# A change to a kernel

A Trainium2 kernel in raw Bass. Each change is traced through the code before it is run; then its result is given, and at the end why.

## The inputs

From the reference program:

~~~python
D_MODEL = 1024
BATCH = 1
SEQ = 1024
DEPTH = 1
DEC_BATCH = 8
DEC_SEQ = 16
PAST_LEN = 1024
CHUNK = 64
A_PAST_CHUNKS = 8
A_BAND = A_PAST_CHUNKS + 1
A_REACH = A_PAST_CHUNKS * CHUNK
N_HEADS_A = 8
HEAD_DIM_A = 64
WIDTH_A = N_HEADS_A * HEAD_DIM_A
REL_CLIP = 128
N_HEADS_B = 4
HEAD_DIM_B = 128
WIDTH_B = N_HEADS_B * HEAD_DIM_B
CONV_W = 4
B_CONV_DIM = 3 * WIDTH_B
N_HEADS_X = 4
HEAD_DIM_X = D_MODEL // N_HEADS_X
N_MEM = 256
D_FF = 2816
EPS = 1e-6
OFF_A = 0
OFF_B = OFF_A + 3 * WIDTH_A
OFF_Z = OFF_B + B_CONV_DIM
OFF_BETA = OFF_Z + WIDTH_B
OFF_DECAY = OFF_BETA + N_HEADS_B
OFF_GATE = OFF_DECAY + N_HEADS_B
N_IN = OFF_GATE + 2 * D_MODEL
kernel_name = 'hybrid_stream_band_attn_gated_delta_step'
~~~

The reference program's inputs, by name, type and shape:

~~~text
x_prompt: float32 [1, 1024, 1024]
x_sample: float32 [8, 16, 1024]
cache_a_k: float32 [1, 8, 512, 8, 64]
cache_a_v: float32 [1, 8, 512, 8, 64]
state_b_conv: float32 [1, 8, 3, 1536]
state_b_s: float32 [1, 8, 4, 128, 128]
cache_mem_k: float32 [1, 8, 256, 4, 256]
cache_mem_v: float32 [1, 8, 256, 4, 256]
mem_prompt: float32 [1, 256, 1024]
ffn1_norm: float32 [1, 1024]
ffn1_w_gate: float32 [1, 1024, 2816]
ffn1_w_up: float32 [1, 1024, 2816]
ffn1_w_down: float32 [1, 2816, 1024]
mix_norm: float32 [1, 1024]
w_in: float32 [1, 1024, 5640]
a_rel_bias: float32 [1, 8, 257]
b_conv_w: float32 [1, 4, 1536]
b_a_log: float32 [1, 4]
b_dt_bias: float32 [1, 4]
b_out_norm: float32 [1, 128]
w_branch_a: float32 [1, 512, 1024]
w_branch_b: float32 [1, 512, 1024]
w_mix_out: float32 [1, 1024, 1024]
xattn_norm: float32 [1, 1024]
mem_norm: float32 [1, 1024]
xattn_wq: float32 [1, 1024, 1024]
xattn_wk: float32 [1, 1024, 1024]
xattn_wv: float32 [1, 1024, 1024]
xattn_wo: float32 [1, 1024, 1024]
ffn2_norm: float32 [1, 1024]
ffn2_w_gate: float32 [1, 1024, 2816]
ffn2_w_up: float32 [1, 1024, 2816]
ffn2_w_down: float32 [1, 2816, 1024]
final_norm: float32 [1024]
~~~

## The kernel

This version passes the check below. Parts that the changes do not touch are left out, as marked.

~~~python
from contextlib import ExitStack
import numpy as np
import concourse.bass as bass
from concourse import mybir
F32 = mybir.dt.float32
F32R = mybir.dt.float32r
ALU = mybir.AluOpType
ACT = mybir.ActivationFunctionType
AX_X = mybir.AxisListType.X
P = 128
D = 1024
KD = D // P
SEQ = 1024
DB, DS = 8, 16
T = SEQ + DB * DS
NT_TILES = T // P
THIRD = T // 3
FF = 2816
NFF = FF // P
HA, DHA, REACH, REL = 8, 64, 512, 128
HB, DHB, CW = 4, 128, 4
HX, DHX, NMEM = 4, 256, 256
WIN = REACH + P
# ... lines 24 to 29 left out
RING = 3
NPS = 4
class Counter:
    def __init__(self, nc, ctx, name):
        self.sem = ctx.enter_context(nc.semaphore(name))
        self.base = 0
        self.at_stage = []
    def at(self, k):
        return self.base + k
# ... lines 39 to 42 left out
def sharing(j, turn):
    return [u for u in range(turn) if slot(u, turn) == slot(j, turn)]
def last_use(j, turn):
    same = sharing(j, turn)
    at = same.index(j)
    return (0, same[at - 1]) if at else (1, same[-1])
def load_units(sp, k, first, turns, turn, at_turn=None, then=None, apart=0):
    def one(i, j):
# ... lines 51 to 53 left out
        sp.dma_start(k.w_raw[slot(j, turn)][:, :], k.units[k.host_unit(k.phase, i, first, j)])\
            .then_inc(k.raw_landed[slot(j, turn)].sem, 16)
# ... lines 56 to 73 left out
    k.ahead = units_ahead(k)
    for j in range(k.ahead):
        users = sharing(j, turn) or [turn - 1]
        sp.wait_ge(k.unit_split.sem, k.unit_split.at(turn * (turns - 1) + users[-1] + 1))
# ... lines 78 to 84 stand in the diff
        s, same = slot(j, turn), sharing(j, turn)
        back, last = last_use(j, turn)
        if not (isinstance(i, int) and i < back):
            used = first if isinstance(i, int) else jobs
            pool.wait_ge(k.dense_done.sem, k.dense_done.at(jobs[-1] * i + (used[last] - jobs[-1] * back)))
        elif left:
            pool.wait_ge(k.dense_done.sem, k.dense_done.at(left[s]))
        pool.wait_ge(k.raw_landed[s].sem, k.raw_landed[s].at(16 * len(same) * i + 16 * (same.index(j) + 1)))
        pool.tensor_tensor(k.w_hi[s][:, :], k.w_raw[s][:, :], k.zero[:, 0:1].to_broadcast([P, D]), ALU.add)\
            .then_inc(k.unit_hi.sem, 1)
        pool.wait_ge(k.unit_hi.sem, k.unit_hi.at(turn * i + (j + 1)))
        pool.tensor_tensor(k.w_lo[s][:, :], k.w_raw[s][:, :], k.w_hi[s][:, :].bitcast(F32),
                           ALU.subtract).then_inc(k.unit_split.sem, 1)
# ... lines 98 to 117 stand in the diff
        if part == 1 and between:
            between()
        for i, (wh, wl, xh, xl) in enumerate(tiles):
            mm = pe.matmul(out, wl if part == 2 else wh, (xl if part == 1 else xh)[:, n0:n1],
# ... lines 122 to 126 left out
    for sig in (k.unit_hi, k.unit_split):
# ... lines 128 to 130 left out
class Stage:
    def __init__(self, k, sync, gpsimd, tensor, scalar, vector):
        self.k, self.number, self.phase, self.first_unit = k, len(k.stages), k.phase, k.next_unit
        self.sync, self.gpsimd, self.tensor, self.scalar, self.vector = sync, gpsimd, tensor, scalar, vector
        for c in k.counters:
            c.at_stage.append(c.base)
        k.stages.append(self)
    def enter(self):
        k = self.k
        for c in k.counters:
# ... lines 141 to 147 stand in the diff
        @block.sync
        def _(sp):
            for s in stages:
                s.enter().sync(sp)
        @block.gpsimd
        def _(pool):
# ... lines 154 to 156 left out
        def _(pe):
# ... lines 158 to 160 left out
        def _(act):
# ... lines 162 to 164 left out
        def _(dve):
            for s in stages:
                s.enter().vector(dve)
class Filler:
    PIECES = 3 * KD
    def __init__(self, main, units, plan, ahead=0, period=None, shift=0, slots=None):
        self.main, self.units, self.plan, self.ahead = main, units, plan, ahead
        self.period, self.shift, self.slots = period or main + units, shift, slots
        self.count = 3 * units
        assert sum(plan) == self.count * self.PIECES, sum(plan)
    def jobs(self):
        return tuple(3 * (u + 1) for u in range(self.main + self.units))
    def products(self, k, pe, i, place, xh, xl):
        turn, per_turn = self.period, 3 * self.period
        slots = self.slots or [slot(u, turn) for u in range(turn)]
        first = sum(self.plan[:place])
        for m in range(first, first + self.plan[place]):
            g, r = 3 * self.main + m // self.PIECES, m % self.PIECES
            u, n, part, c = g // 3, g % 3, r // KD, r % KD
            if r == 0:
                if n == 0:
                    pe.wait_ge(k.unit_split.sem, k.unit_split.at(turn * i + (turn * self.ahead + self.shift + u + 1)))
                pe.wait_ge(k.evacuated.sem, k.evacuated.at(per_turn * i + (per_turn * self.ahead + 3 * self.shift + max(g + 1, 2))))
            w = (k.w_lo if part == 2 else k.w_hi)[slots[u]]
            mm = pe.matmul(k.ps[g % 2][:, 0:THIRD], w[:, c * P:(c + 1) * P],
                           (xl if part == 1 else xh)[:, c, n * THIRD:(n + 1) * THIRD], start=(r == 0),
                           stop=(r == self.PIECES - 1))
            if r == self.PIECES - 1:
                mm.then_inc(k.dense_done.sem, 1)
    def finished(self, place, places=1):
# ... lines 195 to 202 stand in the diff
    hid = nc.alloc_sbuf_tensor_at(name + "_hid", [P, 2, THIRD], F32, offset=work + 20 * T)
    JOBS = 36
# ... lines 205 to 218 stand in the diff
    def tensor(pe):
        def turn(i):
            order = order_of(i)
            for g, (u, n) in enumerate(order):
                if n == 0:
                    pe.wait_ge(k.unit_split.sem, k.unit_split.at(6 * i + (u + 1)))
# ... lines 225 to 228 left out
                if g < NPS:
                    pe.wait_ge(k.x_added.sem, k.x_added.at(24 * i + (g + 1)))
                else:
                    u0, n0 = order[g - NPS]
                    if u0 % 2 == 0:
                        pe.wait_ge(k.gate_ready.sem, k.gate_ready.at(6 * i + (gates_of(i).index((u0 // 2, n0)) + 1)))
                    else:
                        pe.wait_ge(k.gate_used.sem, k.gate_used.at(6 * i + (u0 // 2 * 3 + n0 + 1 + 3)))
# ... lines 237 to 246 stand in the diff
            pe.wait_ge(k.unit_split.sem, k.unit_split.at(6 * i + 6))
            for n in range(3):
                pe.wait_ge(k.h_ready.sem, k.h_ready.at(6 * i + (3 + n + 1)))
                for d in range(KD):
                    if g >= 12 + NPS:
                        pe.wait_ge(k.x_added.sem, k.x_added.at(24 * i + (g - 12 + 1)))
# ... lines 253 to 256 left out
                    tiles = [(k.w_hi[1 + c][:, d * P:(d + 1) * P], k.w_lo[1 + c][:, d * P:(d + 1) * P],
                              h_hi[:, c, :], h_lo[:, c, :]) for c in range(2)]
# ... lines 259 to 274 stand in the diff
            for c, n in gates or gates_of(i):
                g = at[2 * c, n]
                act.wait_ge(k.dense_done.sem, k.dense_done.at(JOBS * i + (g + 1)))
                act.wait_ge(k.gate_used.sem, k.gate_used.at(6 * i + (3 * c + n + 1)))
# ... lines 279 to 288 stand in the diff
            norm.gather(act, 2)
            norm.root(act, 2)
            turn(0, gates_of(0)[0:2])
            norm.upper(act, 2)
        if bias_rows:
            act.wait_ge(k.unit_split.sem, k.unit_split.at(3))
# ... lines 295 to 315 left out
    def vector(dve):
        def hidden(i, first, last):
            at = {un: g for g, un in enumerate(order_of(i))}
            for c in range(2):
                for n in range(3):
# ... lines 321 to 324 left out
                    cols = slice(n * THIRD, (n + 1) * THIRD)
                    dve.wait_ge(k.dense_done.sem, k.dense_done.at(JOBS * i + (g + 1)))
                    dve.wait_ge(k.gate_ready.sem, k.gate_ready.at(6 * i + (gates_of(i).index((c, n)) + 1)))
                    up = k.ps[g % NPS][:, 0:THIRD]
                    dve.tensor_tensor(hid[:, j % 2, :], up, gate[:, n, :], ALU.mult).then_inc(k.hid_made.sem, 1)
# ... lines 330 to 333 left out
                    dve.tensor_tensor(h_lo[:, c, cols], hid[:, j % 2, :], h_hi[:, c, cols].bitcast(F32),
                                      ALU.subtract).then_inc(k.h_ready.sem, 1)
        def turn(i, first=0):
            hidden(i, first, 6)
            g = 12
            for n in range(3):
                for d in range(KD):
                    dve.wait_ge(k.dense_done.sem, k.dense_done.at(JOBS * i + (g + 1)))
                    xs = x[:, d, n * THIRD:(n + 1) * THIRD]
# ... lines 343 to 366 stand in the diff
        sig.base += 6 * turns
    return stage
class NormSignals:
    def __init__(self, k, name):
        self.nsq, self.ntotal = k.counter(name + "_squared"), k.counter(name + "_total")
        self.nparts, self.ngathered = k.counter(name + "_parts"), k.counter(name + "_gathered")
        self.nln, self.nrinv = k.counter(name + "_ln"), k.counter(name + "_rinv")
        self.nscaled, self.nhi = k.counter(name + "_scaled"), k.counter(name + "_upper")
        self.nsplit = [k.counter(f"{name}_lower{h}") for h in range(2)]
        self.nout = [k.counter(f"{name}_stored{b}") for b in range(2)]
class Norm:
    def __init__(self, nc, k, signals, name, x, gains, hi, lo, work, width, cols, squares_at,
                 rinv_at=None, out=None, kept=None):
        self.k, self.s, self.x, self.gains, self.hi, self.lo, self.out = k, signals, x, gains, hi, lo, out
        self.nb, self.width = width // cols, cols
        self.tmp = nc.alloc_sbuf_tensor_at(name + "_tmp", [P, 2, KD, cols], F32, offset=work)
        self.rinv = nc.alloc_sbuf_tensor_at(name + "_rinv", [P, 2, cols], F32,
                                            offset=work + 8 * KD * cols if rinv_at is None else rinv_at)
        self.squares = nc.alloc_sbuf_tensor_at(name + "_squares", [P, KD, (kept or self.nb) * cols], F32, offset=squares_at)
        self.kept = kept or self.nb
    def cols(self, n):
        return slice(n * self.width, (n + 1) * self.width)
    def square_cols(self, n):
        return self.cols(n % self.kept)
    def square(self, act, n, halves=(0, 1)):
        s = self.s
        for h in halves:
# ... lines 394 to 403 stand in the diff
                           start=(c < 4), stop=(c >= 4), tile_position=(0, r))
        mm.then_inc(s.nparts.sem, 1)
    def total(self, pe, n):
        k, s = self.k, self.s
        pe.wait_ge(s.ngathered.sem, s.ngathered.at(n + 1))
        pe.matmul(k.ps[4 + n][:, 0:self.width], k.ones[:, :], self.rinv[:, n % 2, :], start=True, stop=True)\
            .then_inc(s.ntotal.sem, 1)
    def gather(self, act, n):
        k, s = self.k, self.s
        act.wait_ge(s.nparts.sem, s.nparts.at(n + 1))
        if n >= 2:
            act.wait_ge(s.nscaled.sem, s.nscaled.at(2 * (n - 1)))
        act.activation(self.rinv[:, n % 2, :], k.ps[4 + n][:, 0:self.width], ACT.Copy).then_inc(s.ngathered.sem, 1)
    def root(self, act, n):
        k, s = self.k, self.s
        act.wait_ge(s.ntotal.sem, s.ntotal.at(n + 1))
        r = self.rinv[:, n % 2, :]
        act.activation(r, k.ps[4 + n][:, 0:self.width], ACT.Ln, bias=k.eps[:, 0:1], scale=1.0 / (32 * D))\
            .then_inc(s.nln.sem, 1)
        act.wait_ge(s.nln.sem, s.nln.at(n + 1))
        act.activation(r, r, ACT.Exp, scale=-0.5).then_inc(s.nrinv.sem, 1)
    def scale(self, dve, n):
        s, b = self.s, n % 2
        if n >= 2 and self.out is None:
            dve.wait_ge(s.nsplit[0].sem, s.nsplit[0].at(n - 1))
            dve.wait_ge(s.nsplit[1].sem, s.nsplit[1].at(n - 1))
        elif n >= 2:
            dve.wait_ge(s.nout[b].sem, s.nout[b].at(32 * (n // 2)))
        for c in range(KD):
            self.scale_chunk(dve, n, c)
    def scale_chunk(self, dve, n, c):
        s, b = self.s, n % 2
        if c == 0:
            dve.wait_ge(s.nrinv.sem, s.nrinv.at(n + 1))
        mm = dve.scalar_tensor_tensor(out=self.tmp[:, b, c, :], in0=self.x[:, c, self.cols(n)],
                                      scalar=self.gains[:, c:c + 1], in1=self.rinv[:, b, :], op0=ALU.mult, op1=ALU.mult)
        if c % 4 == 3:
            mm.then_inc(s.nscaled.sem, 1)
    def upper(self, act, n, halves=(0, 1)):
        s = self.s
        for h in halves:
            c = slice(4 * h, 4 * h + 4)
            act.wait_ge(s.nscaled.sem, s.nscaled.at(2 * n + h + 1))
            act.activation(self.hi[:, c, self.cols(n)], self.tmp[:, n % 2, c, :], ACT.Copy).then_inc(s.nhi.sem, 1)
# ... lines 448 to 454 left out
    def tensor(self, pe):
        for n in range(self.nb):
            self.sums(pe, n)
            self.total(pe, n)
    def lower_both(self, dve, n):
        self.lower(dve, n, 0)
        self.lower(dve, n, 1)
# ... lines 462 to 473 left out
    def vector(self, dve, both=False):
        for n in range(self.nb):
            self.scale(dve, n)
            if self.out is None:
                self.lower(dve, n, 0)
                if both:
                    self.lower(dve, n, 1)
# ... lines 481 to 483 left out
    def done(self):
        s, nb = self.s, self.nb
        for sig, n in ((s.nsq, 2), (s.nparts, 1), (s.ngathered, 1), (s.ntotal, 1), (s.nln, 1), (s.nrinv, 1), (s.nscaled, 2)):
# ... lines 487 to 493 left out
def last_norm_phase(nc, k, norm):
    def sync(sp):
        for n in range(norm.nb):
            for h in range(2):
                c = slice(4 * h, 4 * h + 4)
                sp.wait_ge(norm.s.nscaled.sem, norm.s.nscaled.at(2 * n + h + 1))
                sp.dma_start(norm.out[:, c, norm.cols(n)], norm.tmp[:, n % 2, c]).then_inc(norm.s.nout[n % 2].sem, 16)
        for b in range(2):
            sp.wait_ge(norm.s.nout[b].sem, norm.s.nout[b].at(32 * len(range(b, norm.nb, 2))))
    def gpsimd(_):
        pass
    def tensor(pe):
        norm.sums(pe, 2)
        norm.total(pe, 2)
    def scalar(act):
        act.wait_ge(k.x_added.sem, k.x_added.at(NPS))
        norm.square(act, 2, (1,))
        norm.gather(act, 2)
        norm.root(act, 2)
    def vector(dve):
        norm.scale(dve, 1)
        norm.scale(dve, 2)
# ... lines 516 to 526 stand in the diff
        self.eps = nc.alloc_sbuf_tensor_at("eps", [P, 1], F32, offset=at + 1024)
        self.zero = nc.alloc_sbuf_tensor_at("zero", [P, 1], F32, offset=at + 1056)
        self.gains = nc.alloc_sbuf_tensor_at("gains", [P, 6 * KD], F32, offset=at + 1088)
        at += 1088 + 6 * KD * 4
        self.w_raw = [nc.alloc_sbuf_tensor_at(f"w_raw{s}", [P, D], F32, offset=at + 4096 * s) for s in range(RING)]
        self.w_hi = [nc.alloc_sbuf_tensor_at(f"w_hi{s}", [P, D], F32R, offset=at + 4096 * (RING + s))
                     for s in range(RING)]
        self.w_lo = [nc.alloc_sbuf_tensor_at(f"w_lo{s}", [P, D], F32R, offset=at + 4096 * (2 * RING + s))
                     for s in range(RING)]
# ... lines 536 to 538 left out
        self.raw_landed = [self.counter(f"raw_landed{s}") for s in range(RING)]
        self.unit_hi, self.unit_split = self.counter("unit_hi"), self.counter("unit_split")
        self.dense_done, self.evacuated = self.counter("dense_done"), self.counter("evacuated", 2)
        self.gate_ready, self.gate_used = self.counter("gate_ready"), self.counter("gate_used", 3)
        self.hid_made, self.h_ready = self.counter("hid_made"), self.counter("h_ready")
        self.x_added = self.counter("x_added", NPS)
        self.norm = [NormSignals(self, f"norm{b}") for b in range(2)]
        self.merged_hi, self.merged_split = self.counter("merged_hi"), self.counter("merged_split")
        self.x_loaded = self.counter("x_loaded")
        self.loaded = self.counter("loaded")
# ... lines 549 to 609 left out
        self.x_landed = [self.counter(f"x_landed{c}") for c in range(KD)]
# ... lines 611 to 626 left out
        self.b_loaded = self.counter("b_loaded")
        self.kv_done, self.s_out, self.yb_stored = (self.counter("kv_done", 1), self.counter("s_out", 48),
# ... lines 629 to 642 stand in the diff
        s = Counter(self.nc, self.ctx, name)
        self.counters.append(s)
# ... lines 645 to 647 left out
class BiasRows:
    def __init__(self, nc, k, work):
        self.k, self.far = k, NBIAS - (2 * REL + 1)
        self.rows = nc.alloc_sbuf_tensor_at("bias_rows", [P, HA, NBIAS], F32, offset=work)
# ... lines 652 to 654 left out
    def spread(self, dve):
        dve.wait_ge(self.k.table_loaded.sem, self.k.table_loaded.at(16))
        dve.tensor_copy(self.rows[:, :, 0:self.far], self.rows[:, :, self.far:self.far + 1]
                        .to_broadcast([P, HA, self.far])).then_inc(self.k.rows_made.sem, 1)
# ... lines 659 to 664 left out
class FirstHead:
    def __init__(self, nc, k, work):
        self.k, self.pad = k, nc.alloc_sbuf_tensor_at("b_pad", [P, 3, T], F32, offset=work)
# ... lines 668 to 679 left out
def attention_phase(nc, k, norm, decay, head, xh, xl, x, x_to, work):
    at = [work]
# ... lines 682 to 687 left out
    at[0] = work + 4 * KD * T
# ... lines 689 to 697 left out
    PAIRS, ND = HA // 2, 2
# ... lines 699 to 705 left out
    STEPS, SAMPLE, FULL = len(TILES), TILES.index(None), 4
# ... lines 707 to 731 left out
        load_units(sp, k, k.next_unit, 1, 7, then=store_x)
# ... lines 733 to 1172 left out
        at = [SBUF_END - 4 * (NM * P + DB) - 3 * 4 * KD * 8 - 32 * 3 - 736 - 3 * 160]
# ... lines 1174 to 1177 left out
        self.k, self.offset = k, at[0]
# ... lines 1179 to 1189 left out
        self.banks, self.raw, self.sums = (k.ps[7], k.ps[2], k.ps[3]), k.ps[7][:, 400:], k.ps[3]
    def load(self, sp):
        k = self.k
        for dst, src in ((self.consts[:], k.b_consts), (self.w8[:], k.w_beta_decay),
                         (self.rate[:], k.a_log.partition_broadcast(P)), (self.dtb[:], k.dt_bias.partition_broadcast(P)),
                         (self.gn[:], k.b_gain)):
# ... lines 1196 to 1212 left out
        for dst, m16, m in ((0, self.upto16, self.upto), (64, self.same16, k.ones[:, :])):
# ... lines 1214 to 1226 left out
    def scalar_behind(self, act):
        k, t2, t3 = self.k, self.t2, self.t3
        act.wait_ge(k.pre.sem, k.pre.at(10))
        act.activation(t2[:], t2[:], ACT.Exp).then_inc(k.pre_act.sem, 1)
        act.wait_ge(k.pre_act.sem, k.pre_act.at(5))
        act.wait_ge(k.pre.sem, k.pre.at(12))
        act.activation(self.per[:, :, 2, :], t3[:], ACT.Exp).then_inc(k.pre_act.sem, 1)
# ... lines 1234 to 1292 left out
    def __init__(self, nc, k, work):
        self.k = k
        def tile(name, t, c, n, dt):
            return nc.alloc_sbuf_tensor_at(name, [P, n, THIRD], dt, offset=work + 4 * (t * T + c * THIRD))
        self.hi = [tile(f"y_a_hi{n}", 0, 4 * n, 4, F32R) for n in range(2)]
        places = ([(5, 0, 3, 0), (7, 0, 1, 3)], [(7, 1, 2, 0), (9, 0, 2, 2)])
        self.raw, self.lo = ([[(c0, n, tile(f"y_a_{kind}{h}{c0}", t, c, n, dt)) for t, c, n, c0 in places[h]]
                              for h in range(2)] for kind, dt in (("raw", F32), ("lo", F32R)))
# ... lines 1301 to 1309 left out
    def upper(self, act, h):
        k = self.k
        act.wait_ge(k.ya_landed[h].sem, k.ya_landed[h].at(64))
        for c0, n, raw in self.raw[h]:
            a = act.activation(self.hi[h][:, c0:c0 + n, :], raw[:, :, :], ACT.Copy)
        a.then_inc(k.third_hi.sem, 1)
# ... lines 1316 to 1318 left out
        for (c0, n, raw), (_, _, lo) in zip(self.raw[h], self.lo[h]):
# ... lines 1320 to 1323 left out
def delta_phase(nc, k, decay, head, branch, xh, xl, work):
    at = [work]
# ... lines 1326 to 1330 left out
        return nc.alloc_sbuf_tensor_at(name, shape, F32, offset=offset)
# ... lines 1332 to 1357 left out
    ND = 2
    LV = 18
    KEYS = 6
    OUT_FROM = 6
    START, GROUP, BEFORE, AFTER, LEVEL = 0, 1, 4, 5, 6
    W = LEVEL + 2 * LV
    STEP, SAMPLE, END, LAST = W + 3, W + 19, W + 21, W + 22
    ZED = 2
    OWN = 1 + KEYS
# ... lines 1367 to 1585 left out
        def square(b, n, src):
            if not isinstance(n, int) or n >= 2:
                act.wait_ge(k.sq_summed.sem, k.sq_summed.at(n - 1))
            act.activation(sq[:, b, :], src, ACT.Square).then_inc(k.squared.sem, 1)
        def root(r, n, src, scale):
            act.wait_ge(k.sq_summed.sem, k.sq_summed.at(n + 1))
            act.activation(r, src[:, 0:THIRD], ACT.Ln, bias=k.eps[:, 0:1], scale=scale)\
                .then_inc(k.lned.sem, 1)
            act.wait_ge(k.lned.sem, k.lned.at(n + 1))
            act.activation(r, r, ACT.Exp, scale=-0.5).then_inc(k.rooted.sem, 1)
# ... lines 1596 to 1711 left out
    def vector(dve):
# ... lines 1713 to 1717 left out
        def finish_output(i, g, part, first=None):
# ... lines 1719 to 1727 left out
        def turn(i, final):
            rounds = 9 * i + KEYS
            first = rounds + (0 if final else KEYS)
# ... lines 1731 to 1849 left out
    for sig, n in ((k.squared, 9), (k.lned, 9), (k.sq_summed, 9), (k.rooted, 9),
# ... lines 1851 to 1856 left out
                   (k.s_final, 1), (k.s_out, 32), (k.o_scaled, 3), (k.o_normed, 3),
                   (k.nt_made, 3), (k.first_mask, 3), (k.s_decayed, 1)):
# ... lines 1859 to 1871 stand in the diff
            pe.wait_ge(k.evacuated.sem, k.evacuated.at(g + 1))
        elif g < 4:
            pe.wait_ge(k.pt_ready.sem, k.pt_ready.at(g - 3))
    def turn_last(self, pe):
        k = self.k
        pe.wait_ge(k.evacuated.sem, k.evacuated.at(2))
        for h in range(2):
            mm = pe.transpose(k.ps[3][:, h * P:(h + 1) * P], self.kv[:, 1, h * P:(h + 1) * P], k.ident[:, :])
        mm.then_inc(k.turned.sem, 1)
# ... lines 1881 to 1912 stand in the diff
            mm.then_inc(k.turned.sem, 1)
        for j in range(UNITS):
# ... lines 1915 to 1938 stand in the diff
            if j < UNITS:
                act.wait_ge(k.dense_done.sem, k.dense_done.at(j + 1))
                act.wait_ge(k.kv_slot[j % 2].sem, k.kv_slot[j % 2].at(32 * (j // 2) + 32))
                act.activation(kv[:, j % 2, :], k.ps[j % 2][:, 0:NMEM], ACT.Copy).then_inc(k.evacuated.sem, 1)
                act.wait_ge(k.evacuated.sem, k.evacuated.at(j + 1 + 2))
                act.dma_start(k.mem_out[j], kv[:, j % 2, :]).then_inc(k.kv_slot[j % 2].sem, 16)
            if j >= 1:
                act.wait_ge(k.turned.sem, k.turned.at(j))
                act.activation(nat[:, (j - 1) % 2, :], k.ps[2 + (j - 1) % 2][:, 0:NMEM], ACT.Copy)\
# ... lines 1948 to 1964 stand in the diff
    for b in range(2):
        k.kv_slot[b].base += 16 * n
# ... lines 1967 to 1971 left out
def merge_phase(nc, k, branch, yh, yl, y_raw, hi, lo, work):
    def pair(name, at):
        return nc.alloc_sbuf_tensor_at(name, [P, 2, THIRD], F32, offset=work + at)
# ... lines 1975 to 1977 left out
    order = job_order(KD)
# ... lines 1979 to 1989 left out
    def done(j):
        return HALVES.index((j, 1)) + 1 if j < FRONT else 2 * j + 2
# ... lines 1992 to 2140 left out
    for sig in (k.merged, k.gated, k.gate_sigmoid, k.merged_hi, k.merged_split):
# ... lines 2142 to 2147 left out
def residual_phase(nc, k, x, xh, xl, tail, o_raw=None, x_from=None, merged=False):
    front = RING if o_raw is not None else 0
    BACK = KD - RING
    order = [(u, n) for n in range(3) for u in range(front)] + [(u, n) for u in range(front, BACK) for n in range(3)] + \
        [(u, n) for n in range(3) for u in range(BACK, KD)]
    SUMMED = {3 * BACK + RING: 0, 3 * BACK + 2 * RING: 1}
# ... lines 2154 to 2156 left out
    left = (-6, 0, -12) if merged else (0, 0, -6 * HX)
# ... lines 2158 to 2231 left out
        for sig in (k.third_hi, k.third_split):
# ... lines 2233 to 2236 left out
    for sig in (k.dense_done, k.x_added):
        sig.base += len(order)
    return stage
def cross_phase(nc, k, norm, xh, xl, o_raw, room1, room2):
    at = {1: room1, 2: room2}
# ... lines 2242 to 2259 left out
    OWN = slice(2 * HX - 2, 2 * HX)
# ... lines 2261 to 2270 left out
        for dst, src in streams(HX - 1):
# ... lines 2272 to 2368 left out
    def scalar(act):
        def evacuate(i, g, ahead):
            u, n = (g // 3, g % 3) if ahead else (g % 2, g // 2)
            act.wait_ge(k.dense_done.sem, k.dense_done.at(6 * i + (6 * ahead + g + 1)))
            act.activation(qn[:, u, n * THIRD:(n + 1) * THIRD], k.ps[g % 2][:, 0:THIRD], ACT.Copy,
                           scale=DHX ** -0.5).then_inc(k.evacuated.sem, 1)
# ... lines 2375 to 2392 left out
        def turn(i, fill):
# ... lines 2394 to 2412 left out
            def copy_o(s):
# ... lines 2414 to 2418 left out
                if fill:
                    act.wait_ge(k.kv_slot[b].sem, k.kv_slot[b].at(16 * (5 - b) * i + (16 * (s // 2) + 32)))
                    dst = oc[:, b]
                else:
                    dst = o_raw[:, OWN, s * P:(s + 1) * P]
# ... lines 2424 to 2527 left out
    for sig, n in ((k.dense_done, 6), (k.evacuated, 6), (k.scored, STEPS), (k.maxed, STEPS), (k.score_read, STEPS),
                   (k.inverted, STEPS), (k.normed, STEPS), (k.turned, STEPS), (k.pt_ready, STEPS), (k.valued, STEPS),
                   (k.o_read, READ), (k.ys_turned, 1), (k.a_loaded, 32), (k.streams_loaded, 80), (k.qbd_ready, 1)):
# ... lines 2531 to 2533 left out
    for sig in (k.third_hi, k.third_split):
# ... lines 2535 to 2543 left out
def by_frame(a):
    return a.rearrange("c p t -> p c t")
def hybrid_layer(nc, io):
    with ExitStack() as ctx:
        k = Core(nc, ctx)
        k.units, k.xt, k.memt, k.gains_dram, k.ident_dram = (io[n] for n in ("units", "xt", "memt", "gains_dram",
                                                                             "ident_dram"))
# ... lines 2551 to 2561 left out
        big = KD * T * 4
        r1 = k.arena
        r2 = r1 + 2 * big
        def split_pair(name, at):
            return (nc.alloc_sbuf_tensor_at(name + "_hi", [P, KD, T], F32R, offset=at),
                    nc.alloc_sbuf_tensor_at(name + "_lo", [P, KD, T], F32R, offset=at + big))
        xh1, xl1 = split_pair("x1", r1)
# ... lines 2569 to 2586 stand in the diff
            def _(dve):
# ... lines 2588 to 2605 stand in the diff
        delta = delta_phase(nc, k, decay, head, branch, xh1, xl1, r2)
        y_raw = nc.alloc_sbuf_tensor_at("y_raw", [P, KD, T], F32, offset=r1 + big)
        merge = merge_phase(nc, k, branch, xh1, xl1, y_raw, xh2, xl2, r2 + 2 * big)
        work = r1 + big
        n3 = norm("n3", x_late, 2, xh2, xl2, r2, r2 + 2 * big, work)
        mix = residual_phase(nc, k, x_late, xh2, xl2, n3, x_from=k.x_dram, merged=True)
        o_raw = nc.alloc_sbuf_tensor_at("o_raw", [P, KD, T], F32, offset=r2 + big)
        cross = cross_phase(nc, k, n3, xh2, xl2, o_raw, work, r2 + 2 * big)
        n4 = norm("n4", x_late, 3, xh2, xl2, work, r2 + 2 * big, work + 24 * T, kept=2)
        wo = residual_phase(nc, k, x_late, xh2, xl2, n4, o_raw)
# ... lines 2616 to 2622 stand in the diff
    return w.reshape(kk // P, P, m // P, P).transpose(2, 1, 0, 3).reshape(m // P, P, kk)
def weight_units(a):
# ... lines 2625 to 2695 left out
~~~

## The check

Each version is built for the chip and then run in the instruction-level simulator with its race detector on. The run must end, and the outputs must be finite and agree with the reference within bounds. A version can fail by a data race, a semaphore race, a deadlock, NaN or inf, wrong values, a read of memory that it has not written, or a refusal by the build. The simulator fills memory that was never written with NaN and refuses most reads of bytes that still belong to an earlier tile.

## Change 1, to the kernel above

~~~diff
--- before.py
+++ after.py
@@ -78,7 +78,7 @@
         sp.dma_start(k.w_raw[j][:, :], k.units[k.host_unit(k.phase + 1, 0, first + turns * turn, j)]).then_inc(k.raw_landed[j].sem, 16)
 def units_ahead(k):
     return min(RING, k.turn_sizes[k.phase + 1]) if k.phase + 1 < len(k.turn_sizes) else 0
-def split_units(pool, k, turns, jobs, first=None, left=None):
+def split_units(pool, k, turns, jobs, first=None, left=None, then=None):
     turn = len(jobs)
     first = first or jobs
     def one(i, j):
@@ -98,20 +98,23 @@
     for j in range(turn):
         if j or not k.split_ahead:
             one(0, j)
+        if then and j == 0:
+            then()
     if turns > 1:
         with pool.Fori(1, turns) as i:
             for j in range(turn):
                 one(i, j)
     k.split_ahead = units_ahead(k) > 0
     if k.split_ahead:
-        users = sharing(0, turn)
-        pool.wait_ge(k.dense_done.sem, k.dense_done.at(jobs[-1] * (turns - 1) + jobs[users[-1]]))
-        pool.wait_ge(k.raw_landed[0].sem, k.raw_landed[0].at(16 * len(users) * turns + 16))
-        pool.tensor_tensor(k.w_hi[0][:, :], k.w_raw[0][:, :], k.zero[:, 0:1].to_broadcast([P, D]), ALU.add)\
-            .then_inc(k.unit_hi.sem, 1)
-        pool.wait_ge(k.unit_hi.sem, k.unit_hi.at(turns * turn + 1))
-        pool.tensor_tensor(k.w_lo[0][:, :], k.w_raw[0][:, :], k.w_hi[0][:, :].bitcast(F32),
-                           ALU.subtract).then_inc(k.unit_split.sem, 1)
+        split_next(pool, k, turns, turn, jobs[-1] * (turns - 1) + jobs[sharing(0, turn)[-1]])
+def split_next(pool, k, turns, turn, done):
+    pool.wait_ge(k.dense_done.sem, k.dense_done.at(done))
+    pool.wait_ge(k.raw_landed[0].sem, k.raw_landed[0].at(16 * len(sharing(0, turn)) * turns + 16))
+    pool.tensor_tensor(k.w_hi[0][:, :], k.w_raw[0][:, :], k.zero[:, 0:1].to_broadcast([P, D]), ALU.add)\
+        .then_inc(k.unit_hi.sem, 1)
+    pool.wait_ge(k.unit_hi.sem, k.unit_hi.at(turns * turn + 1))
+    pool.tensor_tensor(k.w_lo[0][:, :], k.w_raw[0][:, :], k.w_hi[0][:, :].bitcast(F32),
+                       ALU.subtract).then_inc(k.unit_split.sem, 1)
 def product(pe, out, tiles, n0, n1, between=None):
     last = len(tiles) - 1
     for part in range(3):
@@ -141,7 +144,7 @@
             c.base = c.at_stage[self.number]
         k.phase, k.next_unit = self.phase, self.first_unit
         k.ahead = min(RING, k.turn_sizes[self.phase]) if 0 < self.phase < len(k.turn_sizes) else 0
-        k.split_ahead = self.phase > 1
+        k.split_ahead = self.phase > 0
         return self
 def run_stages(nc, *stages):
     with nc.Block() as block:
@@ -195,8 +198,7 @@
         a = sum(self.plan[:place])
         b = sum(self.plan[:place + places])
         return [3 * self.main + g for g in range(self.count) if a < (g + 1) * self.PIECES <= b]
-def ffn_phase(nc, k, name, norm, x, xh, xl, work, tail, bias_rows=None, memory=None):
-    turns = NFF // 2
+def ffn_phase(nc, k, name, norm, x, xh, xl, work, tail, bias_rows=None, memory=None, turns=NFF // 2, start=None):
     h_hi = nc.alloc_sbuf_tensor_at(name + "_h_hi", [P, 2, T], F32R, offset=work)
     h_lo = nc.alloc_sbuf_tensor_at(name + "_h_lo", [P, 2, T], F32R, offset=work + 8 * T)
     gate = nc.alloc_sbuf_tensor_at(name + "_gate", [P, 3, THIRD], F32, offset=work + 16 * T)
@@ -205,14 +207,21 @@
     by_unit = [(u, n) for u in range(4) for n in range(3)]
     by_third = [(u, n) for n in range(3) for u in range(3)] + by_unit[9:]
     LAST = turns - 1
+    SUMMED, TOTAL = ({2: 2}, {0: 1, 3: 2}) if start else ({1: 2}, {2: 2})
     def order_of(i):
         return by_third if norm and isinstance(i, int) and i == 0 else by_unit
     def gates_of(i):
         return [(u // 2, n) for u, n in order_of(i) if u % 2 == 0]
     def sync(sp):
-        load_units(sp, k, k.next_unit, turns, 6)
+        if start:
+            load_units(sp, k, k.next_unit, turns, 6, lambda i: start.load_x(sp, 1), lambda: start.load_rest(sp))
+        else:
+            load_units(sp, k, k.next_unit, turns, 6)
     def gpsimd(pool):
-        if norm:
+        if start:
+            split_units(pool, k, turns, (3, 6, 9, 12, 36, 36), (7, 8, 9, 12, 36, 36), None,
+                        lambda: start.square_other(pool, 1))
+        elif norm:
             split_units(pool, k, turns, (3, 6, 9, 12, 36, 36), (7, 8, 9, 12, 36, 36), (-1, 0, -2))
         else:
             split_units(pool, k, turns, (3, 6, 9, 12, 36, 36), None, (-3, 0, -1))
@@ -237,10 +246,10 @@
                 tiles = [(k.w_hi[u % RING][:, c * P:(c + 1) * P], k.w_lo[u % RING][:, c * P:(c + 1) * P],
                           xh[:, c, :], xl[:, c, :]) for c in range(KD)]
                 mm = product(pe, k.ps[g % NPS][:, 0:THIRD], tiles, n * THIRD, (n + 1) * THIRD,
-                             (lambda: norm.total(pe, 2)) if order is by_third and g == 2 else None)
+                             (lambda: norm.total(pe, TOTAL[g])) if order is by_third and g in TOTAL else None)
                 mm.then_inc(k.dense_done.sem, 1)
-                if order is by_third and g == 1:
-                    norm.sums(pe, 2)
+                if order is by_third and g in SUMMED:
+                    norm.sums(pe, SUMMED[g])
                 if memory and isinstance(i, int) and i == 0 and g == 0:
                     memory.turn_last(pe)
             g = 12
@@ -259,16 +268,23 @@
                     mm = product(pe, k.ps[g % NPS][:, 0:THIRD], tiles, n * THIRD, (n + 1) * THIRD)
                     mm.then_inc(k.dense_done.sem, 1)
                     g += 1
+                    if start:
+                        if n == 0 and d == 4:
+                            tail.sums(pe, 0)
+                        if n == 1 and d == 0:
+                            tail.total(pe, 0)
+                        continue
                     if isinstance(i, int) and i == LAST and n >= 1 and d == 4:
                         tail.sums(pe, n - 1)
                     if isinstance(i, int) and i == LAST and n >= 1 and d == 5:
                         tail.total(pe, n - 1)
-        if memory:
-            memory.norm_split(pe)
+        if start:
+            start.tensor(pe)
         turn(0)
-        with pe.Fori(1, LAST) as i:
-            turn(i)
-        turn(LAST)
+        if LAST:
+            with pe.Fori(1, LAST) as i:
+                turn(i)
+            turn(LAST)
     def scalar(act):
         def turn(i, gates=None):
             at = {un: g for g, un in enumerate(order_of(i))}
@@ -279,10 +295,23 @@
                 act.activation(gate[:, n, :], k.ps[g % NPS][:, 0:THIRD], ACT.Silu).then_inc(k.gate_ready.sem, 1)
         def third_added(n):
             act.wait_ge(k.x_added.sem, k.x_added.at(24 * LAST + NPS + 8 * (n + 1)))
-        if memory:
-            memory.norm_split(act)
         if bias_rows:
+            act.wait_ge(k.dense_done.sem, k.dense_done.at(0))
             bias_rows.load(act)
+        if start:
+            start.scalar(act)
+            turn(0, gates_of(0)[0:1])
+            norm.upper(act, 1)
+            start.wait_x(act, 2)
+            norm.square(act, 2)
+            turn(0, gates_of(0)[1:2])
+            norm.gather(act, 2)
+            norm.root(act, 2)
+            turn(0, gates_of(0)[2:3])
+            norm.upper(act, 2)
+            turn(0, gates_of(0)[3:])
+            start.scalar_behind(act, tail)
+            return
         if norm:
             norm.square(act, 2, (1,))
             norm.upper(act, 1, (1,))
@@ -343,24 +372,39 @@
                     dve.scalar_tensor_tensor(out=xs, in0=k.ps[g % NPS][:, 0:THIRD], scalar=0.5, in1=xs,
                                              op0=ALU.mult, op1=ALU.add).then_inc(k.x_added.sem, 1)
                     g += 1
+                    if start:
+                        if n == 1:
+                            tail.scale_chunk(dve, 0, d)
+                        if n == 2 and d == 2:
+                            tail.lower_both(dve, 0)
+                        continue
                     if isinstance(i, int) and i == LAST and 12 + 13 < g <= 12 + 21:
                         tail.scale_chunk(dve, 0, g - 26)
                         if g == 33 and tail.out is None:
                             tail.lower_both(dve, 0)
-        if norm:
+        if start:
+            start.vector(dve)
+            hidden(0, 0, 1)
+            norm.scale(dve, 2)
+            norm.lower_both(dve, 2)
+        elif norm:
             norm.scale(dve, 2)
             hidden(0, 0, 1)
             norm.lower_both(dve, 2)
         if bias_rows:
             bias_rows.spread(dve)
         turn(0, 1 if norm else 0)
-        with dve.Fori(1, LAST) as i:
-            turn(i)
-        turn(LAST)
+        if LAST:
+            with dve.Fori(1, LAST) as i:
+                turn(i)
+            turn(LAST)
     stage = Stage(k, sync, gpsimd, tensor, scalar, vector)
     units_done(k, turns, 6)
     if norm:
         norm.done()
+    if start:
+        start.done()
+        tail.done()
     k.dense_done.base += JOBS * turns
     k.x_added.base += 24 * turns
     for sig in (k.gate_used, k.gate_ready, k.hid_made, k.h_ready):
@@ -394,10 +438,16 @@
             c = slice(4 * h, 4 * h + 4)
             act.activation(self.squares[:, c, self.square_cols(n)], self.x[:, c, self.cols(n)], ACT.Square)\
                 .then_inc(s.nsq.sem, 1)
-    def sums(self, pe, n):
+    def square_other(self, eng, n, h):
+        c = slice(4 * h, 4 * h + 4)
+        x = self.x[:, c, self.cols(n)]
+        eng.tensor_tensor(self.squares[:, c, self.square_cols(n)], x, x, ALU.mult).then_inc(self.s.nsq.sem, 1)
+    def sums(self, pe, n, both=False):
         k, s = self.k, self.s
+        if both:
+            pe.wait_ge(s.nsq.sem, s.nsq.at(2 * n + 2))
         for c in range(KD):
-            if c % 4 == 0:
+            if c % 4 == 0 and not both:
                 pe.wait_ge(s.nsq.sem, s.nsq.at(2 * n + c // 4 + 1))
             r = 32 * (c % 4)
             mm = pe.matmul(k.ps[4 + n][r:r + 32, 0:self.width], k.ones[:, 0:32], self.squares[:, c, self.square_cols(n)],
@@ -516,11 +566,65 @@
     stage = Stage(k, sync, gpsimd, tensor, scalar, vector)
     norm.done()
     return stage
+class Start:
+    def __init__(self, k, norm, x, mem):
+        self.k, self.norm, self.x, self.mem = k, norm, x, mem
+    def load_x(self, sp, n):
+        c = self.norm.cols(n)
+        sp.dma_start(self.x[:, :, c], by_frame(self.k.xt)[:, :, c]).then_inc(self.k.x_landed[n].sem, 16)
+    def load_rest(self, sp):
+        self.load_x(sp, 2)
+        sp.dma_start(self.mem[:], by_frame(self.k.memt)).then_inc(self.k.x_loaded.sem, 16)
+    def wait_x(self, eng, n):
+        eng.wait_ge(self.k.x_landed[n].sem, self.k.x_landed[n].at(16))
+    def square_other(self, eng, n):
+        s = self.norm.s
+        self.wait_x(eng, n)
+        if n:
+            eng.wait_ge(s.nsq.sem, s.nsq.at(2 * n))
+        self.norm.square_other(eng, n, 1)
+    def tensor(self, pe):
+        self.norm.sums(pe, 0, True)
+        self.norm.total(pe, 0)
+        self.norm.sums(pe, 1, True)
+    def scalar(self, act):
+        act.preload_act_table_set("natural_log_exp_and_others")
+        self.wait_x(act, 0)
+        self.norm.square(act, 0, (0,))
+        self.norm.gather(act, 0)
+        self.norm.root(act, 0)
+        self.wait_x(act, 1)
+        self.norm.square(act, 1, (0,))
+        self.norm.upper(act, 0)
+        self.norm.gather(act, 1)
+        self.norm.root(act, 1)
+    def scalar_behind(self, act, own):
+        k = self.k
+        for sig in self.norm.s.nsplit:
+            act.wait_ge(sig.sem, sig.at(self.norm.nb))
+        act.wait_ge(k.x_loaded.sem, k.x_loaded.at(16))
+        act.preload_act_table_set("natural_log_exp_and_others")
+        own.square(act, 0)
+        own.gather(act, 0)
+        own.root(act, 0)
+        own.upper(act, 0)
+    def vector(self, dve):
+        k = self.k
+        self.square_other(dve, 0)
+        dve.wait_ge(k.loaded.sem, k.loaded.at(0))
+        for n in range(2):
+            self.norm.scale(dve, n)
+            self.norm.lower_both(dve, n)
+    def done(self):
+        k = self.k
+        for n in range(3):
+            k.x_landed[n].base += 16
+        k.x_loaded.base += 16
 class Core:
     def __init__(self, nc, ctx):
         self.nc, self.ctx, self.tokens, self.next_unit = nc, ctx, [], 0
         self.counters, self.stages = [], []
-        self.turn_sizes, self.phase, self.ahead, self.split_ahead = (2 * KD, 6, 7, 6, 4, 5, KD, KD, 2, KD, 6), 0, 0, False
+        self.turn_sizes, self.phase, self.ahead, self.split_ahead = (6, 2 * KD, 6, 7, 6, 4, 5, KD, KD, 2, KD, 6), 0, 0, False
         at = (nc.sbuf_base + 63) // 64 * 64
         self.ones = nc.alloc_sbuf_tensor_at("ones", [P, P], F32, offset=at)
         self.ident = nc.alloc_sbuf_tensor_at("ident", [P, P], F32, offset=at + 512)
@@ -629,14 +733,16 @@
                                                     self.counter("yb_stored", 16))
     def host_unit(self, phase, i, first, j):
         mixers, gates = 2 * KD + 3 * NFF, 2 * KD + 3 * NFF + 28
-        if phase == 2:
+        if phase < 3:
+            return (2 * KD + j, j, 6 * i + (2 * KD + 6 + j))[phase]
+        if phase == 3:
             return mixers + (2, 0, 1, 3, 4, 5, 9)[j]
-        if phase == 3:
+        if phase == 4:
             last = isinstance(i, int) and i == HA // 2 - 2
             return mixers + 6 if last and j == 5 else 7 * i + (mixers + 7 + (0, 1, 3, 4, 5, 9)[j])
-        if phase == 4:
+        if phase == 5:
             return gates + j
-        if phase == 5:
+        if phase == 6:
             return 7 * i + (mixers + 13) if j == 2 else 4 * i + (gates + 4 + (j if j < 2 else j - 1))
         return self.turn_sizes[phase] * i + (first + j)
     def counter(self, name, tokens=0):
@@ -1859,13 +1965,10 @@
         sig.base += n * HB
     return stage
 class MemoryEnd:
-    def __init__(self, nc, k, norm, work):
-        self.k, self.norm = k, norm
+    def __init__(self, nc, k, work):
+        self.k = k
         self.kv = nc.alloc_sbuf_tensor_at("m_kv", [P, 2, NMEM], F32, offset=work)
         self.nat = nc.alloc_sbuf_tensor_at("m_nat", [P, 2, NMEM], F32, offset=work + 8 * NMEM)
-    def norm_split(self, eng):
-        for sig in self.norm.s.nsplit:
-            eng.wait_ge(sig.sem, sig.at(0))
     def bank_free(self, pe, g):
         k = self.k
         if g < 2:
@@ -1881,32 +1984,27 @@
     def stored(self, act):
         for sig in self.k.kv_slot:
             act.wait_ge(sig.sem, sig.at(32))
-def memory_phase(nc, k, own_norm, norm, xh, xl, work, end):
+def memory_phase(nc, k, own_norm, xh, xl, end):
     kv, nat = end.kv, end.nat
-    pe_norm = {3: [lambda pe: norm.sums(pe, 0)], 5: [lambda pe: norm.total(pe, 0), lambda pe: norm.sums(pe, 1)],
-               7: [lambda pe: norm.total(pe, 1), lambda pe: norm.sums(pe, 2)], 9: [lambda pe: norm.total(pe, 2)]}
-    act_norm = {0: [lambda act: norm.square(act, 0)], 1: [lambda act: norm.square(act, 1)],
-                2: [lambda act: norm.square(act, 2)], 4: [lambda act: norm.gather(act, 0)],
-                5: [lambda act: norm.root(act, 0), lambda act: norm.upper(act, 0)], 6: [lambda act: norm.gather(act, 1)],
-                7: [lambda act: norm.root(act, 1), lambda act: norm.upper(act, 1)], 8: [lambda act: norm.gather(act, 2)],
-                9: [lambda act: norm.root(act, 2), lambda act: norm.upper(act, 2)]}
     UNITS = 2 * KD
     def sync(sp):
         load_units(sp, k, k.next_unit, 1, UNITS)
     def gpsimd(pool):
-        for j in range(UNITS):
+        for j in range(1, UNITS):
             s = slot(j, UNITS)
             pool.wait_ge(k.unit_hi.sem, k.unit_hi.at(j + 1))
-            if j >= RING:
-                pool.wait_ge(k.dense_done.sem, k.dense_done.at(last_use(j, UNITS)[1] + 1))
+            pool.wait_ge(k.dense_done.sem, k.dense_done.at(last_use(j, UNITS)[1] + 1 if j >= RING else 0))
             pool.tensor_tensor(k.w_lo[s][:, :], k.w_raw[s][:, :], k.w_hi[s][:, :].bitcast(F32), ALU.subtract)\
                 .then_inc(k.unit_split.sem, 1)
+        split_next(pool, k, 1, UNITS, sharing(0, UNITS)[-1] + 1)
     def tensor(pe):
-        own_norm.tensor(pe)
         for h in range(2):
-            pe.wait_ge(own_norm.s.nsplit[h].sem, own_norm.s.nsplit[h].at(1))
+            pe.wait_ge(own_norm.s.nsplit[h].sem, own_norm.s.nsplit[h].at(0))
+        pe.wait_ge(k.loaded.sem, k.loaded.at(0))
         def turn(j):
             pe.wait_ge(k.evacuated.sem, k.evacuated.at(j + 1 + 2))
+            if j < 2:
+                pe.wait_ge(k.x_added.sem, k.x_added.at(NPS - 1 + j))
             for h in range(2):
                 mm = pe.transpose(k.ps[2 + j % 2][:, h * P:(h + 1) * P], kv[:, j % 2, h * P:(h + 1) * P],
                                   k.ident[:, :])
@@ -1915,24 +2013,20 @@
             s = slot(j, UNITS)
             pe.wait_ge(k.unit_split.sem, k.unit_split.at(j + 1))
             pe.wait_ge(k.evacuated.sem, k.evacuated.at(j + 1))
+            if j < 2:
+                pe.wait_ge(k.x_added.sem, k.x_added.at(NPS - 3 + j))
             tiles = [(k.w_hi[s][:, c * P:(c + 1) * P], k.w_lo[s][:, c * P:(c + 1) * P], xh[:, c, :], xl[:, c, :])
                      for c in range(KD)]
             product(pe, k.ps[j % 2][:, 0:NMEM], tiles, 0, NMEM).then_inc(k.dense_done.sem, 1)
             if j >= 1:
                 turn(j - 1)
-            for step in pe_norm.get(j, []):
-                step(pe)
     def scalar(act):
         def unit_upper(j):
             s = slot(j, UNITS)
             act.wait_ge(k.raw_landed[s].sem, k.raw_landed[s].at(16 * (sharing(j, UNITS).index(j) + 1)))
-            if j >= RING:
-                act.wait_ge(k.dense_done.sem, k.dense_done.at(last_use(j, UNITS)[1] + 1))
+            act.wait_ge(k.dense_done.sem, k.dense_done.at(last_use(j, UNITS)[1] + 1 if j >= RING else 0))
             act.activation(k.w_hi[s][:, :], k.w_raw[s][:, :], ACT.Copy).then_inc(k.unit_hi.sem, 1)
-        own_norm.scalar(act)
-        act.wait_ge(k.x_loaded.sem, k.x_loaded.at(16))
-        for j in range(2):
-            unit_upper(j)
+        unit_upper(1)
         for j in range(UNITS + 1):
             if j + 2 < UNITS:
                 unit_upper(j + 2)
@@ -1948,17 +2042,10 @@
                     .then_inc(k.pt_ready.sem, 1)
                 act.wait_ge(k.pt_ready.sem, k.pt_ready.at(j))
                 act.dma_start(k.mem_turned[j - 1], nat[:, (j - 1) % 2, :]).then_inc(k.kv_slot[(j - 1) % 2].sem, 16)
-            for step in act_norm.get(j, []):
-                step(act)
-    def vector(dve):
-        own_norm.vector(dve, both=True)
-        dve.wait_ge(k.x_loaded.sem, k.x_loaded.at(16))
-        norm.vector(dve, both=True)
+    def vector(_):
+        pass
     stage = Stage(k, sync, gpsimd, tensor, scalar, vector)
-    own_norm.done()
-    norm.done()
     units_done(k, 1, UNITS)
-    k.x_loaded.base += 16
     n = UNITS
     for sig in (k.dense_done, k.evacuated, k.turned, k.pt_ready):
         sig.base += n
@@ -2569,18 +2656,19 @@
         xh2, xl2 = split_pair("x2", r2)
         x_early = nc.alloc_sbuf_tensor_at("x_early", [P, KD, T], F32, offset=r2)
         x_late = nc.alloc_sbuf_tensor_at("x_late", [P, KD, T], F32, offset=r1)
-        mem = nc.alloc_sbuf_tensor_at("mem", [P, KD, NMEM], F32, offset=r2 + big)
-        mh, ml = (nc.alloc_sbuf_tensor_at(n, [P, KD, NMEM], F32R, offset=r2 + big + 4 * KD * NMEM * (1 + j))
-                  for j, n in enumerate(("mem_hi", "mem_lo")))
+        room = r2 + big + 23 * T
+        unit = 4 * KD * NMEM
+        mem = nc.alloc_sbuf_tensor_at("mem", [P, KD, NMEM], F32, offset=room + 24 * T)
+        ml, mh = (nc.alloc_sbuf_tensor_at(n, [P, KD, NMEM], F32R, offset=room + unit * (1 + j))
+                  for j, n in enumerate(("mem_lo", "mem_hi")))
         def gain(n):
             return k.gains[:, n * KD:(n + 1) * KD]
         with nc.Block() as block:
             @block.sync
             def _(sp):
-                for dst, src in ((mem[:], by_frame(k.memt)), (k.gains[:], k.gains_dram), (k.ident[:], k.ident_dram)):
+                sp.dma_start(x_early[:, :, 0:THIRD], by_frame(k.xt)[:, :, 0:THIRD]).then_inc(k.x_landed[0].sem, 16)
+                for dst, src in ((k.gains[:], k.gains_dram), (k.ident[:], k.ident_dram)):
                     sp.dma_start(dst, src).then_inc(k.loaded.sem, 16)
-                sp.dma_start(x_early[:], by_frame(k.xt)).then_inc(k.x_loaded.sem, 16)
-                sp.wait_ge(k.loaded.sem, k.loaded.at(48))
                 for s, n in k.tokens:
                     sp.sem_inc(s.sem, n)
             @block.vector
@@ -2588,18 +2676,18 @@
                 dve.memset(k.ones[:, :], 1.0)
                 dve.memset(k.eps[:, :], EPS)
                 dve.memset(k.zero[:, :], 0.0)
-        k.loaded.base += 48
+        k.loaded.base += 32
         def norm(name, x, n, hi, lo, squares_at, work, rinv_at=None, out=None, kept=None):
             return Norm(nc, k, k.norm[(int(name[1]) - 1) % 2], name, x, gain(n), hi, lo, work, T, THIRD, squares_at, rinv_at, out, kept)
-        work = r2 + big + 12 * KD * NMEM
-        n1 = norm("n1", x_early, 0, xh1, xl1, r1, work + 16 * NMEM)
-        memory_end = MemoryEnd(nc, k, n1, r2 + big + 49 * T)
-        memory = memory_phase(nc, k, Norm(nc, k, k.norm[1], "nm", mem, gain(4), mh, ml, work + 16 * NMEM, NMEM, NMEM,
-                                          r2 + big + 4 * KD * NMEM),
-                              n1, mh, ml, work, memory_end)
         work = r2 + big
-        n2 = norm("n2", x_early, 1, xh1, xl1, r1, work + 23 * T)
-        ffn1 = ffn_phase(nc, k, "f1", None, x_early, xh1, xl1, work, n2, BiasRows(nc, k, work + 23 * T), memory_end)
+        n1 = norm("n1", x_early, 0, xh1, xl1, r1, room)
+        own = Norm(nc, k, k.norm[1], "nm", mem, gain(4), mh, ml, room, NMEM, NMEM, room + 2 * unit, room + 3 * unit)
+        start = Start(k, n1, x_early, mem)
+        begin = ffn_phase(nc, k, "f0", n1, x_early, xh1, xl1, work, own, None, None, 1, start)
+        memory_end = MemoryEnd(nc, k, room + 24 * T)
+        memory = memory_phase(nc, k, own, mh, ml, memory_end)
+        n2 = norm("n2", x_early, 1, xh1, xl1, r1, room)
+        ffn1 = ffn_phase(nc, k, "f1", None, x_early, xh1, xl1, work, n2, BiasRows(nc, k, room), memory_end, NFF // 2 - 1)
         decay, head = Decay(nc, k), FirstHead(nc, k, r2)
         attention = attention_phase(nc, k, n2, decay, head, xh1, xl1, x_early, k.x_dram, r2)
         branch = BranchA(nc, k, r2)
@@ -2616,7 +2704,7 @@
         n5 = norm("n5", x_late, 5, None, None, r2, r2 + 2 * big, work + 24 * T, out=by_frame(k.y_out))
         ffn2 = ffn_phase(nc, k, "f2", n4, x_late, xh2, xl2, work, n5)
         last = last_norm_phase(nc, k, n5)
-        run_stages(nc, memory, ffn1, attention, delta, merge, mix, cross,
+        run_stages(nc, begin, memory, ffn1, attention, delta, merge, mix, cross,
                    wo, ffn2, last)
 def stationary(w):
     kk, m = w.shape
~~~

### Trace

1. Hunks in order.
- `split_units` gains `then`. The split-ahead tail becomes `split_next` (`w_hi[0]`, `w_lo[0]`, `unit_hi`, `unit_split`).
- `enter` sets `split_ahead` from phase 1.
- `ffn_phase` gains `turns` and `start`, new places for sums and totals, and new PE, ACT and DVE orders.
- `Norm` gains `square_other` and `sums(both)`.
- New `Start` uses `x_landed[0..2]`, `x_loaded`, `nsq`.
- `turn_sizes` and `host_unit` shift by one phase.
- `memory_phase` drops both norms and unit 0. Its ACT starts with `unit_upper(1)`.
- The layout moves to `room`. The first block no longer waits on `loaded`. `begin` becomes the first stage.

2. Weights. Phase 0 reads units 16+j, phase 1 reads j, phase 2 reads 6i+22+j. With turns 1 and 10, the 11 FFN pairs are covered once, and 6+16+60 = 82 equals the former 16+66. Later phases keep their units.

3. Space, with T = 1152 and THIRD = 384. The FFN work ends at 20T + 3072 B = 22.67T, below 23T. n1's tmp is 24576 B and its rinv 3072 B, so they fill room to room+27648 = room+24T, where `mem` starts. The own norm uses tmp buffer 0 only (nb = 1), room to +8192. `ml` is at 8192, `mh` and the squares at 16384, and rinv runs from 24576 to 26624. Nothing reaches `mem`. NBIAS is left out, so the bias rows' end is not summed.

4. Does own overwrite n1's live tmp? ACT waits for `nsplit` at `nb` = 3 on both halves before `own.square`. DVE writes tmp only after `nrinv`, which follows that. n1's copies have read their data by then.

5. `nsq` has several writers. ACT and DVE make 1 and 2, and `sums(0, True)` waits for 2. ACT's next increment comes after `root(0)`, whose `ntotal` follows that wait. Pool's waits for `nsq.at(2)`. `sums(1, True)` waits for 4, and ACT's square of third 2 follows `root(1)`. Each waited value needs exactly the intended set.

6. First-turn deadlock? By third, the gate jobs are g = 0, 2, 3, 5. `total(1)` sits inside g 0 and needs `gather(1)`, which ACT issues before any gate. ACT then runs gate g 0, `upper(1)` and the square of third 2, which feed `sums(2)` after g 2. Gate (1,0) needs `gate_used` 4: three tokens plus the first `hidden(0, 0, 1)`, now before `scale(dve, 2)`. `total(2)` in g 3 needs `gather(2)`, behind that gate only. No cycle appears. Where `load_units` calls `at_turn` and `then` is left out.

7. Back half. `tail.sums` at n = 0, d = 4 needs `own.square`, after ACT's gates, which depend on no down product. `tail.total` after g 20 needs `gather`, and DVE's `scale_chunk` at n = 1 needs `root`. Each predecessor is already issued.

8. PSUM handover. The last FFN jobs are g 32..35 on ps[0..3], with `x_added` at 21..24 plus 4 tokens, that is 25..28. Memory waits with base 24: `NPS - 3 + j` gives 25, 26 for ps[0], ps[1]; `NPS - 1 + j` gives 27, 28 for ps[2], ps[3]. Exact.

9. Removed waits. `loaded.at(0)` is 32 after the base change. DVE has it before the gains and PE before `ident`. In ffn1, `dense_done.at(0)` is 36+16 = 52, so `bias_rows.load` follows every read of `mh` and `ml`. `kv` lies over `mem`. PE's `nsplit.at(0)` means one own lower per half, so the last DVE read of `mem` precedes any product and hence the first kv write. The x*x on Pool has SBUF operands and is an ordinary elementwise form.

10. Now `unit_hi` across begin and memory. In begin, Pool makes six increments and then runs `split_next(pool, k, 1, 6, 12)`. It waits for `dense_done` 12 and for `raw_landed[0]` 48, writes `w_hi[0]` with increment 7, then `pool.wait_ge(k.unit_hi.sem, k.unit_hi.at(turns * turn + 1))`, which is 7, and reads `w_hi[0]`. In memory, ACT starts with `unit_upper(1)`: it waits for `raw_landed[1]` and for `dense_done.at(0)` = 36, writes `w_hi[1]` and also increments `unit_hi`.

11. Is ACT's increment ordered after Pool's seventh? The 36 products need `unit_split` up to 6 only, that is units 0..5. Pool's unit-0 split for memory comes after those and feeds only memory's first product, job 37. `raw_landed[1]` comes from SP's load-ahead of j = 1, which waits for a unit split (`users[-1] + 1`, 5 if units 1 and 4 share slot 1, as PE's `w_hi[1 + c]` indicates). It never waits for the landing or split of the unit in slot 0. Landing in slot 1 says nothing about Pool's split of the unit in slot 0. ACT's earlier waits in begin concern norms, gates and `x_loaded`; none touches Pool's last split.

12. So a legal schedule exists: Pool's split of unit 0 is late, PE finishes job 36, slot 1 has landed, and ACT's copy raises `unit_hi` to 7. Pool's tensor_tensor for unit 0 then starts, and its wait for 7 is already met by ACT. The subtract reads `w_hi[0]` without the wait covering its writer. The skill's GPSIMD page says consecutive Pool instructions are not a barrier between cores, so program order does not restore what the semaphore was for, though these two share partitions core by core. The usual timing has Pool early (it needs job 12, ACT needs job 36), so the numbers would most likely be right; the defect is the ambiguity. Formerly ACT alone made every memory `unit_hi` increment, units 0 and 1 included, so the question did not arise.

13. Does the end of memory repeat it? Pool waits `unit_hi.at(16)` for j = 15 before `split_next` makes 17, and ACT makes no further increment there. That end is ordered. For j = 1 the wait at 8 needs both increments, so it is sound.

14. Ranking. Space, banks, `nsq` and order of work hold on the printed lines. The one open place is `unit_hi` = 7, where ACT's increment for unit 1 and Pool's own for unit 0 are concurrent. A detector that asks whether different increments can meet a wait should report it; one that judges only the actual arrival order would let it pass. The forecast is a semaphore race.

Verdict before the run: it fails with a semaphore race (chance of passing: 36 in 100).

### Result

The version failed with a semaphore race.

~~~text
SemaphoreRace: Activation (I-12679) increments semaphore 103:unit_hi from 7 to 8 and is not ordered after Pool (I-742)'s wait for it >= 7, which can be met by Pool (I-740) (incremented it to 7) and also by this update: on hardware the wait may pass after either.
~~~

## Trying a fix

Step 10 found it, and steps 11 and 12 gave its reach: I-740 is Pool's seventh `unit_hi` increment in `split_next`, and I-12679 is Activation's `unit_upper(1)`. The repair must order that copy after I-742's wait; Pool's following `unit_split` increment, `at(1)` = 7, supplies that.

~~~diff
--- before.py
+++ after.py
@@ -2027,4 +2027,5 @@
             act.wait_ge(k.dense_done.sem, k.dense_done.at(last_use(j, UNITS)[1] + 1 if j >= RING else 0))
             act.activation(k.w_hi[s][:, :], k.w_raw[s][:, :], ACT.Copy).then_inc(k.unit_hi.sem, 1)
+        act.wait_ge(k.unit_split.sem, k.unit_split.at(1))
         unit_upper(1)
         for j in range(UNITS + 1):
~~~

Pool raises `unit_split` to 7 only after its wait on `unit_hi`, so every Activation increment of `unit_hi` in memory now follows that wait. Pool's split needs job 12 and slot 0's landing, nothing from memory's Activation, so no cycle arises. No counts or space change. Pool's own later `unit_split` increments follow the counted ones. The remaining risk is a later fault in memory or `ffn1` that the stopped run hid, notably around left-out lines. Chance of passing: 77 in 100.

The patched version passed the check.

The run confirms that the one added wait cures the fault: Activation's first increment in memory now follows Pool's wait through Pool's own `unit_split` increment. The patched version was not run on a chip. The repair did not have to order the copy after I-742's wait: an order after I-740's increment, which that wait counts, would also have been enough. The base of 6 behind `unit_split.at(1)` = 7 is set in left-out lines; the message's wait for 7 on `unit_hi`, which the printed loop names together with `unit_split`, agrees with it. The wait gives up one overlap: Activation's copy of unit 1 can no longer run before Pool has split unit 0. The rest of the change stays, and the printed lines show no other place to mend.

## Why change 1 failed

For a wait for at least a count, an increment that the wait did not count is safe when it is ordered after the wait, or after the increments that the wait counted. It races when it is ordered after neither and the wait can also be met by it in place of a counted one, as here. Whether a chip would suffer harm is unclear, since Pool's write of `w_hi[0]` and its subtract start at the same partition, so each core reads only what it wrote itself.

The trace in hindsight. Steps 10 to 12 decided it, and the message confirms their pair and value.

Step 10's "`raw_landed[0]` 48" recounts correctly: with units 0 and 3 in slot 0, 16·2·1 + 16 = 48. Step 13's 16 and 17 hold, counted from the memory stage's base of 6; its 8 is a full count.

One clause of step 13 is false for the failing version: the wait at 8 does not need both increments. `unit_upper(2)` waits only for its own landing and `dense_done.at(0)`, so Activation's increments for units 1 and 2 could reach 8 without Pool's. Unit 1's copy is among them either way, so its subtract still has its data. In the patched version Activation starts after Pool's seventh increment, and the clause holds. Step 6 lists four of the six gate jobs; g = 6 and 8 belong to them too, which leaves its conclusion standing.

Step 11's load-ahead order rests partly on the left-out slot rule, step 6 leaves the call places in `load_units` open, and step 3 leaves NBIAS unsummed. The patched version, which differs by one wait, passed, so these doubts raised no failure in the simulator.

To carry over. Where more than one engine increments a counting semaphore, check for each wait for at least a count that every increment which the wait does not count, and by which the wait could be met in place of a counted one, is ordered after the wait, or after the increments which it counts. An order that only the usual timing gives is not enough. A stage boundary where a change hands an increment to a different engine is one place to look.
